# A change to a kernel

A Trainium2 kernel in Tile for eight cores. Each change is traced through the code before it is run; then its result is given, and at the end why.

## The inputs

From the reference program:

~~~python
D_MODEL = 1024
BATCH = 1
SEQ = 512
DEPTH = 2
DA_HEADS = 4
DA_QK_DIM = 64
DA_V_DIM = 2 * DA_QK_DIM
RET_HEADS = 4
RET_QK_DIM = 64
RET_V_DIM = 64
RET_CHUNK = 128
SC_WIDTH = 256
SC_GROUPS = 4
CONV_W = 3
D_FF = 2816
REL_BUCKETS = 32
REL_MAX_DIST = 128
ROPE_THETA = 10000.0
Q_BLOCK = 128
EPS = 1e-6
N_BRANCH = 3
DA_QK_W = DA_HEADS * 2 * DA_QK_DIM
DA_V_W = DA_HEADS * DA_V_DIM
RET_QK_W = RET_HEADS * RET_QK_DIM
RET_V_W = RET_HEADS * RET_V_DIM
IN_SPLITS = (DA_QK_W, DA_QK_W, DA_V_W,
             RET_QK_W, RET_QK_W, RET_V_W, RET_V_W,
             SC_WIDTH, SC_WIDTH, SC_WIDTH,
             N_BRANCH * D_MODEL)
IN_WIDTH = 2 * DA_QK_W + DA_V_W + 2 * RET_QK_W + 2 * RET_V_W + 3 * SC_WIDTH + N_BRANCH * D_MODEL
kernel_name = "hybrid_gated_diffattn_retention_shortconv"
_drawn_inputs = setup_float32
def setup_float32(seed: int = 0) -> dict:
    key = jax.random.key(0)
    ks = jax.random.split(key, 24)
    f32 = jnp.float32
    nrm = lambda k, shape, s: jax.random.normal(k, shape, f32) * s
    gain = lambda k, shape: 1.0 + 0.05 * jax.random.normal(k, shape, f32)
    return {
        "x": nrm(ks[0], (BATCH, SEQ, D_MODEL), 1.0),
        "rel_bias": nrm(ks[1], (REL_BUCKETS, DA_HEADS), 0.5),
        "norm_mix_g": gain(ks[2], (DEPTH, D_MODEL)),
        "w_in": nrm(ks[3], (DEPTH, D_MODEL, IN_WIDTH), D_MODEL ** -0.5),
        "b_gate": nrm(ks[4], (DEPTH, N_BRANCH * D_MODEL), 0.02),
        "da_q_norm_g": gain(ks[5], (DEPTH, DA_QK_DIM)),
        "da_k_norm_g": gain(ks[6], (DEPTH, DA_QK_DIM)),
        "da_lambda": nrm(ks[7], (DEPTH, 4, DA_QK_DIM), 0.1),
        "da_subln_g": gain(ks[8], (DEPTH, DA_V_DIM)),
        "ret_norm_g": gain(ks[9], (DEPTH, RET_V_DIM)),
        "sc_conv_w": nrm(ks[10], (DEPTH, CONV_W, SC_WIDTH), CONV_W ** -0.5),
        "sc_conv_b": nrm(ks[11], (DEPTH, SC_WIDTH), 0.02),
        "w_branch_da": nrm(ks[12], (DEPTH, DA_V_W, D_MODEL), DA_V_W ** -0.5),
        "w_branch_ret": nrm(ks[13], (DEPTH, RET_V_W, D_MODEL), RET_V_W ** -0.5),
        "w_branch_sc": nrm(ks[14], (DEPTH, SC_WIDTH, D_MODEL), SC_WIDTH ** -0.5),
        "w_out": nrm(ks[15], (DEPTH, D_MODEL, D_MODEL), 0.5 * D_MODEL ** -0.5),
        "norm_ffn_g": gain(ks[16], (DEPTH, D_MODEL)),
        "w_ffn_in": nrm(ks[17], (DEPTH, D_MODEL, 2 * D_FF), D_MODEL ** -0.5),
        "ffn_conv_w": nrm(ks[18], (DEPTH, CONV_W, D_FF), CONV_W ** -0.5),
        "ffn_conv_b": nrm(ks[19], (DEPTH, D_FF), 0.02),
        "w_ffn_out": nrm(ks[20], (DEPTH, D_FF, D_MODEL), 0.5 * D_FF ** -0.5),
    }
def setup_float32(seed=0):
    import zlib
    import numpy as np
    out = dict(_drawn_inputs(seed))
    spreads = {}
    factors = {'b_gate': 8.0,
     'da_q_norm_g': 3.538,
     'da_k_norm_g': 3.935,
     'da_subln_g': 3.94,
     'ret_norm_g': 4.405,
     'sc_conv_b': 7.136,
     'ffn_conv_b': 7.273}
    for name, (base, spread) in spreads.items():
        noise = np.random.default_rng([zlib.crc32(name.encode()), seed]).standard_normal(out[name].shape)
        drawn = base * np.exp(spread * noise) if base else spread * noise
        out[name] = __import__('jax').numpy.asarray(drawn.astype(out[name].dtype))
    for name, factor in factors.items():
        out[name] = (out[name] * factor).astype(out[name].dtype)
    return out
def setup_inputs():
    return {k: jnp.asarray(v).astype(jnp.bfloat16) for k, v in setup_float32(0).items()}
~~~

## The kernel

This version passes the check below. Parts that the changes do not touch are left out, as marked.

~~~python
import math
import numpy as np
import ml_dtypes
import concourse.bass as bass
from concourse import mybir
G8 = [list(range(8))]
AF = mybir.ActivationFunctionType
ALU = mybir.AluOpType
AX = mybir.AxisListType
BF = mybir.dt.bfloat16
F32 = mybir.dt.float32
HF = mybir.dt.float16
S, D, FF = 512, 1024, 2816
H = 2
TH = 4 // H
RW = 16 * TH
NG = 128 // RW
CW = D // NG
JB = CW // 128
NS = TH * 128
EW = 128 // NG
VW = 32 // NG
OW = EW + 2 * VW
EPS = 1e-6
PRIO = {
# ... lines 26 to 34 left out
    "rg": ((1.71, 8.1), (0.73, 5.62)),
    "sc": ((9.43, 4.09), (9.43, 4.09)),
    "ffn": ((10.46, 10.26), (10.46, 12.22)),
    "bulk": ((4.13, 7.38), (4.13, 6.83)),
    "gates": ((15.1, 8.74), (10.69, 8.74)),
}
FT = [(0, 128), (128, 128), (256, 96)]
def input_shard_spec():
    c8 = ("core_a", "core_b", "hbm")
    return {
        "rel_bias": (None, ("core_a", "core_b")),
        "sc_conv_w": (None, None, c8),
        "sc_conv_b": (None, c8),
        "ffn_conv_w": (None, None, c8),
        "ffn_conv_b": (None, c8),
        "w_ffn_out": (None, c8, None),
    }
def _bucket(n):
    nf = np.maximum(n, 1).astype(np.float32)
    large = 16 + (np.log(nf / np.float32(16)) / np.float32(math.log(8.0)) * np.float32(16)).astype(np.int32)
    return np.where(n < 16, n, np.minimum(large, 31))
# ... lines 56 to 81 left out
def kernel(tc, ins, outs):
    nc = tc.nc
    P, SP = nc.gpsimd, nc.sync
    class InOrder:
        def __init__(self, engine):
            self.engine, self.last = engine, None
        def __getattr__(self, name):
            f = getattr(self.engine, name)
            if name in ("dma_start", "partition_id"):
                return f
            def call(*args, **kw):
                inst = f(*args, **kw)
                if self.last is not None:
                    tc.add_manual_dep(inst.ins, self.last, mybir.DependencyInfo(mybir.DependencyClass.NoSync, mybir.DependencyReason.DATA), reason="issue order")
                self.last = inst.ins.name
                return inst
            return call
    V, A, T = InOrder(nc.vector), InOrder(nc.scalar), InOrder(nc.tensor)
    pid = SP.partition_id()
    tb = {k: nc.inline_tensor(v, name="tab_" + k) for k, v in _tables().items()}
    scratch = nc.dram_tensor("toep", [128, 640], BF)
    def coll(out, in_, kind, pat, stream, **sizes):
        with tc.collective(replica_groups=G8, shared_outs=[out], sems=1, stream=stream) as cc:
            (recv,) = cc.sems
            inc = cc.remote_dma_broadcast_einops(out, in_, remote_sem=recv, sizes=sizes or None, **{kind: pat})
            cc.wait_inc(recv, inc, acquire=[out])
    from contextlib import ExitStack
    with ExitStack() as es:
        cp = es.enter_context(tc.sbuf_pool(name="const", bufs=1))
# ... lines 111 to 118 left out
        xs = ap_.tile([64, D], BF, name="xs")
# ... lines 120 to 122 left out
        xr = [ap_.tile([128, CW], F32, name=f"xr{hf}") for hf in range(H)]
        idh = cp.tile([128, 128], HF, name="idh")
        A.dma_start(out=idh[:], in_=tb["idh"][:, :])
        vr = cp.tile([32, 128], BF, name="vr")
        A.dma_start(out=vr[0:16, :], in_=ins["norm_mix_g"].rearrange("l (k p) -> (l k) p", p=128))
        A.dma_start(out=vr[16:32, :], in_=ins["norm_ffn_g"].rearrange("l (k p) -> (l k) p", p=128))
        ones = cp.tile([1, 128], BF, name="ones")
        V.memset(ones[:], 1.0)
        mhalf = cp.tile([128, 8], F32, name="mhalf")
        V.memset(mhalf[:], -0.5)
        epsc = cp.tile([128, 1], F32, name="epsc")
        V.memset(epsc[:], EPS)
        warm = cp.tile([1, 1], F32, name="warm")
        A.preload_act_table_set("natural_log_exp_and_others")
        A.activation(warm[:], epsc[0:1, :], AF.Ln)
        idn = cp.tile([128, 128], BF, name="idn")
        V.tensor_copy(idn[:], idh[:])
        sel = cp.tile([128, 128], F32, name="sel")
        gcol = cp.tile([128, 32], F32, name="gcol")
        p_ = pt.tile([128, 512], BF, tag="tr", name="p_")
# ... lines 143 to 145 left out
        cs = cp.tile([128, 4, 128], HF, name="cs")
        dec = cp.tile([128, 512], BF, name="dec")
        qr = cp.tile([4, 64], BF, name="qr")
        scr = cp.tile([8, 32], BF, name="scr")
        fcr = cp.tile([8, 352], BF, name="fcr")
        lam_r = cp.tile([128, 2, 4, 64], BF, name="lam_r")
        bg = cp.tile([1, 2, 3, 128], BF, name="bg")
        gdaf = cp.tile([128, 2, 128], BF, name="gdaf")
        gref = cp.tile([128, 2, 64], BF, name="gref")
        rb = cp.tile([33, 1], BF, name="rb")
        oh = cp.tile([33, 640], BF, name="oh")
        rbb = cp.tile([33, 128], BF, name="rbb")
        tv = cp.tile([128, 640], BF, name="tv")
        Bt = cp.tile([128, 512], BF, name="Bt")
        qcol = cp.tile([64, 4], F32, name="qcol")
        qsc = cp.tile([128, 2], F32, name="qsc")
        sccol = cp.tile([32, 8], F32, name="sccol")
        fcol = cp.tile([128, 3, 8], F32, name="fcol")
        lp = cp.tile([128, 2, 2, 64], F32, name="lp")
        ls = cp.tile([128, 2, 2], F32, name="ls")
        nlam = cp.tile([128, 2], F32, name="nlam")
        gdas = cp.tile([128, 2, EW], F32, name="gdas")
        gres = cp.tile([128, 2, 2, VW], F32, name="gres")
        def consts_dma():
            V.memset(rb[32:33, :], -1e30)
            P.dma_start(out=rb[0:32, :], in_=ins["rel_bias"][:, :])
            P.dma_start(out=oh[:], in_=tb["oh"][:, :])
            P.dma_start(out=cs[:], in_=tb["cs"][:, :, :])
            P.dma_start(out=qr[0:2, :], in_=ins["da_q_norm_g"][:, :])
            P.dma_start(out=qr[2:4, :], in_=ins["da_k_norm_g"][:, :])
            P.dma_start(out=scr[0:6, :], in_=ins["sc_conv_w"].rearrange("l k c -> (l k) c"))
            P.dma_start(out=scr[6:8, :], in_=ins["sc_conv_b"][:, :])
        def consts_attn():
            V.tensor_copy(rbb[:], rb[:, 0:1].to_broadcast([33, 128]))
            pv = pb.tile([128, 2, 512], F32, tag="big", name="pv")
# ... lines 181 to 186 left out
            p_ = pt.tile([128, 512], BF, tag="tr", name="p_")
# ... lines 188 to 191 left out
            p_ = pt.tile([128, 512], BF, tag="tr", name="p_")
            T.transpose(p_[0:32, 0:8], scr[:], idn[0:8, 0:8])
            V.tensor_copy(sccol[:], p_[0:32, 0:8])
        def late_dma():
            SP.dma_start(out=fcr[0:6, :], in_=ins["ffn_conv_w"].rearrange("l k c -> (l k) c"))
            SP.dma_start(out=fcr[6:8, :], in_=ins["ffn_conv_b"][:, :])
            SP.dma_start(out=lam_r[:], in_=ins["da_lambda"].rearrange("l f d -> (l f d)").partition_broadcast(128).rearrange("p (l f d) -> p l f d", l=2, f=4))
            SP.dma_start(out=gdaf[:], in_=ins["da_subln_g"].rearrange("l d -> (l d)").partition_broadcast(128).rearrange("p (l d) -> p l d", l=2))
            SP.dma_start(out=gref[:], in_=ins["ret_norm_g"].rearrange("l d -> (l d)").partition_broadcast(128).rearrange("p (l d) -> p l d", l=2))
            SP.dma_start(out=sel[:], in_=tb["sel"][:, :])
        def consts_late():
            for i, (c0, cn) in enumerate(FT):
                yield "T", 0.1, {"acq": "tr"}
                p_ = pt.tile([128, 512], BF, tag="tr", name="p_")
# ... lines 206 to 222 left out
        gs = [ap_.tile([128, 2 + S], BF, name=f"gs{i}") for i in range(3)]
        for i in range(3):
            V.memset(gs[i][:, 0:2], 0.0)
        cx = ap_.tile([32, 2 + S], F32, name="cx")
        V.memset(cx[:, 0:2], 0.0)
        W = {}
        loads = []
        def load(out, in_, after=None):
            inst = SP.dma_start(out=out, in_=in_)
            if after:
                tc.add_manual_dep(inst.ins, after, mybir.DependencyInfo(mybir.DependencyClass.Sync, mybir.DependencyReason.DATA), reason="exchange first")
            depth = 3 if len(loads) > 23 else 7
            if len(loads) >= depth:
                tc.add_manual_dep(inst.ins, loads[-depth], mybir.DependencyInfo(mybir.DependencyClass.Sync, mybir.DependencyReason.DATA), reason="load depth")
            loads.append(inst.ins.name)
        def load_in(l, part, half=None):
            h = pid // 2
            if part == 0 and not half:
                W["in", l] = wp.tile([128, 8, 928], BF, tag="w_in", name="w_in")
# ... lines 242 to 257 left out
        def load_mid(l, part):
            if part == 0:
                wda = wp.tile([128, NG, D], BF, tag="w_da", name="w_da")
# ... lines 261 to 263 left out
                wre = wp.tile([8 * VW, NG, D], BF, tag="w_re", name="w_re")
# ... lines 265 to 267 left out
                wsc = wp.tile([128, 2, D], BF, tag="w_sc", name="w_sc")
                s = ins["w_branch_sc"][l].rearrange("(r w p) c -> r p w c", r=8, w=2)
                for r in range(8):
                    load(out=wsc[r * 16:(r + 1) * 16], in_=s[r])
                W["da", l], W["re", l], W["sc", l] = wda, wre, wsc
            else:
                wo = wp.tile([128, NG, JB, D], BF, tag="w_o", name="w_o")
# ... lines 275 to 280 left out
        def load_ffn(l):
            wf = wp.tile([128, 8, 704], BF, tag="w_f", name="w_f")
            src = ins["w_ffn_in"][l].rearrange("(k p) c -> p k c", p=128)
            for k in range(0, 8, 4):
                load(out=wf[:, k:k + 4, 0:352], in_=src[:, k:k + 4, bass.ds(pid * 352, 352)])
                load(out=wf[:, k:k + 4, 352:704], in_=src[:, k:k + 4, bass.ds(FF + pid * 352, 352)])
            w2 = wp.tile([128, 3, D], BF, tag="w_f2", name="w_f2")
            for i, (c0, cn) in enumerate(FT):
                load(out=w2[0:cn, i, :], in_=ins["w_ffn_out"][l, c0:c0 + cn, :])
            W["f", l], W["f2", l] = wf, w2
        HOP = {"T": 0.3, "V": 0.2, "A": 0.2, "P": 0.2}
        free = {"T": 0.0, "V": 0.0, "A": 0.0, "P": 0.0}
        slots = {"big": [0.0], "at": [0.0] * 3, "mx": [0.0], "tr": [0.0] * 2}
        done = {}
        tasks = []
        def prio(kind, l, hf):
            return PRIO[kind][l][hf]
        class Task:
            def __init__(self, key, gen, prio, at=0.0):
                self.key, self.gen, self.prio = key, gen, prio
                self.ready, self.engine = at, None
                self.ask = None
                self.step()
            def step(self):
                try:
                    self.ask = next(self.gen)
                except StopIteration:
                    self.ask = None
                    done[self.key] = self.ready
        def spawn(key, gen, prio, at=0.0):
            task = Task(key, gen, prio, at)
            if task.ask is not None:
                tasks.append(task)
            after(key) if task.ask is None else None
            return task
        clock = [0.0]
        TICK = 3.413
        columns = {}
        def pe_time(start, cost):
            now, left = start, cost / 0.5128
            while left > 1e-6:
                k = int(now / TICK)
                rate = 0.5128 if columns.get(k - 1, 0.0) >= 3.06 else 0.8333
                n = min(left, ((k + 1) * TICK - now) / rate + 1e-6)
                columns[k] = columns.get(k, 0.0) + n
                now += n * rate
                left -= n
            return now
        def drive():
            while tasks:
                best = None
                for n, task in enumerate(tasks):
                    ask = task.ask
                    if ask[0] == "W":
                        if any(k not in done for k in ask[1]):
                            continue
                        est = max([task.ready] + [done[k] + ask[2] for k in ask[1]])
                    else:
                        est = task.ready + (HOP[ask[0]] if ask[0] != task.engine else 0.0)
                        est = max(est, free[ask[0]])
                        if len(ask) > 2 and "acq" in ask[2]:
                            have = slots[ask[2]["acq"]]
                            if not have:
                                continue
                            est = max(est, min(have) + HOP["T"])
                    k = (est, task.prio, n)
                    if best is None or k < best[0]:
                        best = (k, task)
                (est, _, _), task = best
                ask = task.ask
                clock[0] = est
                if ask[0] == "W":
                    task.ready, task.engine = est, None
                    task.step()
                else:
                    opt = ask[2] if len(ask) > 2 else {}
                    if "acq" in opt:
                        have = slots[opt["acq"]]
                        have.remove(min(have))
                    end = pe_time(est, ask[1]) if ask[0] == "T" else est + ask[1]
                    free[ask[0]] = end
                    task.ready, task.engine = end, ask[0]
                    if "rel" in opt:
                        slots[opt["rel"]].append(end)
                    task.step()
                if task.ask is None:
                    tasks.remove(task)
                    after(task.key)
        hT = {}
        got = {}
        kv = {}
        frs = {}
        def gather(hf, hs, key):
            ht = ap_.tile([128, 8 * TH, 8, 16], HF, tag=f"hT{key}{hf}", name=f"hT{key}{hf}")
            with tc.collective(replica_groups=G8, shared_outs=[ht[:]], sems=2, stream=f"h{hf}") as cc:
                incs = []
                for recv, m in zip(cc.sems, (0, 4 * TH)):
                    incs.append(cc.remote_dma_broadcast_einops(ht[:, m:m + 4 * TH], hs[:, m:m + 4 * TH], remote_sem=recv, repeat="R p m a -> S p m R a"))
                for recv, inc, m in zip(cc.sems, incs, (0, 4 * TH)):
                    cc.wait_inc(recv, inc, acquire=[ht[:, m:m + 4 * TH]])
            return ht
        def first_norm():
            junk = wk.tile([64, 512], F32, tag="junk0", bufs=1, name="junk0")
            junk2 = wk.tile([64, 512], F32, tag="junk1", bufs=1, name="junk1")
            ss = sm.tile([128, 1], F32, tag="ss", name="ss")
            sv = sm.tile([128, 1], F32, tag="sv", name="sv")
            A.activation(junk[:, 0:512], xs[:, 0:512], AF.Square, scale=1.0 / 32, accum_out=ss[0:64])
            V.scalar_tensor_tensor(junk2[:], xs[:, 512:1024], 1.0 / D, xs[:, 512:1024], ALU.mult, ALU.mult, accum_out=sv[0:64])
            V.tensor_scalar(sv[0:64], sv[0:64], EPS, None, ALU.add)
            rs = sm.tile([128, 1], F32, tag="rs", name="rs")
            A.activation(rs[0:64], ss[0:64], AF.Ln, bias=sv[0:64])
            A.activation(rs[0:64], rs[0:64], AF.Exp, scale=-0.5)
            hb = wk.tile([64, D], HF, tag="hb0", bufs=1, name="hb0")
            A.preload_act_table_set("exp_and_others")
            V.tensor_scalar(hb[:], xs[:], rs[0:64], None, ALU.mult)
            tp = pt.tile([128, 512], HF, tag="tr", name="tp0")
            for j in range(8):
                T.transpose(tp[:, j * 64:(j + 1) * 64], hb[:, j * 128:(j + 1) * 128], idh[0:64, 0:64])
            for hf in range(H):
                if hf:
                    yield
                hs = wk.tile([128, 8, RW], HF, tag="hs", name="hs")
                V.tensor_tensor(
                    hs[:], tp[:].rearrange("p (k w) -> p k w", k=8)[:, :, hf * RW:(hf + 1) * RW],
                    gcol[:, 0:8].unsqueeze(2).to_broadcast([128, 8, RW]), ALU.mult,
                )
                hT["a", 0, hf] = gather(hf, hs[:].rearrange("p k (t a) -> p (k t) a", a=16), "a")
        def norm_and_gather(l, hf, gbase, key):
            x = xr[hf]
            yield "A", 0.4
            junk = wk.tile([128, CW], F32, tag="junk", name="junk")
            ss = sm.tile([128, 1], F32, tag="ss", name="ss")
            A.activation(junk[:], x[:], AF.Square, scale=1.0 / 32, accum_out=ss[:])
            yield "T", 0.25, {"acq": "tr"}
            pm = pt.tile([128, 512], F32, tag="tr", name="pm")
            T.matmul(pm[:, 0:1], lhsT=sel[:], rhs=ss[:], start=True, stop=True)
            yield "V", 0.07, {"rel": "tr"}
            ms = sm.tile([128, 1], F32, tag="ms", name="ms")
            V.tensor_scalar(ms[:], pm[:, 0:1], EPS, None, ALU.add)
            yield "P", 0.5
            rs = sm.tile([128, 1], F32, tag="rs", name="rs")
            P.tensor_tensor(rs[:], ms[:], mhalf[:, 0:1], ALU.pow)
            yield "V", 0.27
            hb = wk.tile([128, CW], HF, tag="hb", name="hb")
            V.tensor_scalar(hb[:], x[:], rs[:], None, ALU.mult)
            yield "T", 0.2, {"acq": "tr"}
            tp = pt.tile([128, 512], HF, tag="tr", name="tp")
            for j in range(JB):
                T.transpose(tp[:, j * 128:(j + 1) * 128], hb[:, j * 128:(j + 1) * 128], idh[:])
            yield "V", 0.34, {"rel": "tr"}
            hs = wk.tile([128, 8, RW], HF, tag="hs", name="hs")
            V.tensor_tensor(
                hs[:].rearrange("p (n j) w -> p j n w", n=NG),
                tp[:, 0:JB * 128].rearrange("p (j n w) -> p j n w", j=JB, n=NG),
                gcol[:, gbase:gbase + 8].rearrange("p (n j) -> p j n", n=NG).unsqueeze(3).to_broadcast([128, JB, NG, RW]),
                ALU.mult,
            )
            hT[key, l, hf] = gather(hf, hs[:].rearrange("p k (t a) -> p (k t) a", a=16), key)
        def h_rhs(ht, k):
            return ht[:, k * TH:(k + 1) * TH].rearrange("p t r a -> p (t r a)")
        def h_lhs(ht, k, t):
            return ht[:, k * TH + t].rearrange("p r a -> p (r a)")
        def bulk(l, hf):
            if l:
                yield "W", [("add", 0, hf)], 2.2
                yield "W", [("add", 0, hf), ("ffn", 0, 1)] + ([("bulk", 1, 0)] if hf else []), 0.0
            elif hf:
                yield "W", [("bulk", 0, 0)], 0.0
            w = W["in", l]
            ht = hT["a", l, hf]
            split = (l, hf) == (0, 1)
            tags = ("mx", "at") if split else ("big", None)
            prs = []
            order = [(t, k) for t in range(TH) for k in range(8)]
            if (l, hf) == (0, 0):
                order.sort(key=lambda tk: tk[1] // 4)
            if 1:
                for t, k in order:
                    if k % 2 == 0:
                        yield "T", 0.46, ({"acq": tags[t]} if k == 0 and tags[t] else {})
                    if (t, k) == (0, 0):
                        if hf == 0:
                            kv["k", l] = ap_.tile([128, S], HF, tag="kT", name="kT")
                            kv["v", l] = ap_.tile([128, 4, 160], BF, tag="vall", name="vall")
                        osd = wk.tile([128, NG, TH, OW], BF, tag="osd", name="osd")
                        got["osd", l, hf] = osd
                        if not split:
                            pr = pb.tile([128, 2, 512], F32, tag="big", name="pr")
                            prs = [(pr[:], 0, "big")]
                    if split and k == 0:
                        pr = (pa if t else px_).tile([128, 1, 512], F32, tag=tags[t], name="pr1")
                        prs.append((pr[:], t, tags[t]))
                    T.matmul(pr[:, 0 if split else t, 0:448], lhsT=h_lhs(ht, k, t), rhs=w[:, k, 0:448], start=k == 0, stop=k == 7)
            spawn(("qk", l, hf), qk_part(l, hf, prs, osd), prio("qk", l, hf), free["T"])
            yield "T", 1.05, {"acq": "at"}
            psc = pa.tile([128, 512], F32, tag="at", name="psc")
            for k in range(8):
                T.matmul(psc[0:96, 0:NS], lhsT=w[:, k, 448:544], rhs=h_rhs(ht, k), start=k == 0, stop=k == 7)
            spawn(("sc", l, hf), sc_part(l, hf, psc), prio("sc", l, hf), free["T"])
        def gates(l, hf):
            yield "W", [("bulk", l, hf)] + ([("gates", l, 0)] if hf else []), 0.0
            if (l, hf) == (0, 0):
                yield "W", [("gate weights",)], 0.0
            w = W["in", l]
            ht = hT["a", l, hf]
            osg = wk.tile([128, NG, TH, 3 * EW], BF, tag="osg", name="osg")
            for t in range(TH):
                for k in range(8):
                    if k % 2 == 0:
                        yield "T", 0.6 if k == 0 else 0.4, ({"acq": "at"} if k == 0 else {})
                    if k == 0:
                        pg = pa.tile([128, 512], F32, tag="at", name="pg")
                        T.matmul(pg[:, 0:384], lhsT=ones[:], rhs=bg[0:1, l].rearrange("p b c -> p (b c)"), start=True, stop=False)
                    T.matmul(pg[:, 0:384], lhsT=h_lhs(ht, k, t), rhs=w[:, k, 544:928], start=False, stop=k == 7)
                spawn(("gate", l, hf, t), gate_part(l, hf, osg, pg, t), prio("gate", l, hf), free["T"])
        def gate_part(l, hf, osg, pg, t):
            yield "A", 0.4, {"rel": "at"}
            A.activation(
                osg[:, :, t, :].rearrange("p n (b c) -> p n b c", b=3),
                pg[:, 0:384].rearrange("p (b n c) -> p n b c", b=3, n=NG), AF.Tanh, scale=0.5,
            )
            if t == TH - 1:
                yield "W", [("gate", l, hf, 0)], 0.0
                org = ap_.tile([128, 8, 3 * EW], BF, tag=f"org{hf}", name=f"org{hf}")
                coll(org[:], osg[:].rearrange("p n t c -> p (n t) c"), "rearrange", "R (S a) m c -> S (m a) R c", f"g{hf}", a=16)
                got["org", l, hf] = org
        def qk_part(l, hf, prs, osd):
            vall = kv["v", l]
            parts = [(pr[:, :, 0:256].rearrange("p t (x c) -> p t x c", x=2), pr, slice(t0, t0 + TH // len(prs))) for pr, t0, _ in prs]
            k_ = len(prs)
            d = lambda full: full / k_ + 0.1 * (k_ > 1)
            sq = wk.tile([128, TH, 2, 64], F32, tag="sq", name="sq")
            for qk, pr, ts in parts:
                yield "A", d(0.27)
                A.activation(sq[:, ts], qk[:, :, :, 0:64], AF.Square, scale=0.125)
            yield "V", 0.4
            ss = sm.tile([128, TH * 2], F32, tag="qss", name="qss")
            V.reduce_sum(ss[:].rearrange("p (t x) -> p t x", x=2), sq[:], axis=AX.X)
            V.tensor_scalar(ss[:], ss[:], EPS, None, ALU.add)
            yield "P", 0.0
            rs = sm.tile([128, TH * 2], F32, tag="qrs", name="qrs")
            P.tensor_tensor(rs[:], ss[:], mhalf[:, 0:TH * 2], ALU.pow)
            rt = wk.tile([128, TH, 32], F32, tag="rt", name="rt")
            for qk, pr, ts in parts:
                yield "A", d(0.32)
                A.copy(vall[:, hf * TH + ts.start:hf * TH + ts.stop, :], pr[:, :, 256:416])
                yield "A", d(0.1)
                A.activation(rt[:, ts], pr[:, :, 416:448], AF.Tanh, scale=0.5)
            qkb = wk.tile([128, TH, 2, 128], HF, tag="qkb", name="qkb")
            ct = cs[:, hf * TH:(hf + 1) * TH, :]
            ra = wk.tile([128, TH, 2, 64], F32, tag="ra", name="ra")
            rb_ = wk.tile([128, TH, 2, 64], F32, tag="rb_", name="rb_")
            for qk, pr, ts in parts:
                n = ts.stop - ts.start
                yield "V", d(0.34)
                V.tensor_tensor(ra[:, ts], qk[:, :, :, 64:128], ct[:, ts, 0:64].unsqueeze(2).to_broadcast([128, n, 2, 64]), ALU.mult)
                yield "V", d(0.4)
                V.tensor_tensor(rb_[:, ts, :, 0:32], qk[:, :, :, 96:128], ct[:, ts, 64:96].unsqueeze(2).to_broadcast([128, n, 2, 32]), ALU.mult)
                V.tensor_tensor(rb_[:, ts, :, 32:64], qk[:, :, :, 64:96], ct[:, ts, 96:128].unsqueeze(2).to_broadcast([128, n, 2, 32]), ALU.mult)
            for qk, pr, ts in parts:
                n = ts.stop - ts.start
                yield "V", d(0.34)
                V.tensor_tensor(
                    qkb[:, ts, :, 0:64], qk[:, :, :, 0:64],
                    rs[:].rearrange("p (t x) -> p t x", x=2)[:, ts].unsqueeze(3).to_broadcast([128, n, 2, 64]), ALU.mult,
                )
            yield "V", 0.34
            V.tensor_tensor(qkb[:, :, :, 64:128], ra[:], rb_[:], ALU.add)
            got["qkb", l, hf] = qkb
            spawn(("rg", l, hf), rg_part(osd, rt, prs), prio("rg", l, hf), free["V"])
        def rg_part(osd, rt, prs):
            for pr, t0, tag in prs:
                yield "V", 0.2 / len(prs), {"rel": tag}
                for t in range(TH // len(prs)):
                    V.scalar_tensor_tensor(
                        osd[:, :, t0 + t, EW + VW:EW + 2 * VW], rt[:, t0 + t, :].rearrange("p (n e) -> p n e", n=NG), 1.0,
                        pr[:, t, 416:448].rearrange("p (n e) -> p n e", n=NG), ALU.add, ALU.mult,
                    )
        def sc_part(l, hf, psc):
            scr3 = [wk.tile([32, NS], F32, tag=f"sc{n}", name=f"sc{n}") for n in range(3)]
            for n in (1, 2, 0):
                yield "A", 0.27, ({} if n else {"rel": "at"})
                A.copy(scr3[n][:], psc[n * 32:(n + 1) * 32, 0:NS])
            yield "V", 0.34
            o0 = hf * NS
            V.tensor_tensor(cx[:, 2 + o0:2 + o0 + NS], scr3[2][:], scr3[1][:], ALU.mult)
            yield "A", 0.27
            sy = wk.tile([32, NS], F32, tag="sy", name="sy")
            wc = lambda k: sccol[:, l * 3 + k:l * 3 + k + 1]
            A.activation(sy[:], cx[:, 2 + o0:2 + o0 + NS], AF.Identity, bias=sccol[:, 6 + l:7 + l], scale=wc(2))
            yield "V", 0.4
            V.scalar_tensor_tensor(sy[:], cx[:, 1 + o0:1 + o0 + NS], wc(1), sy[:], ALU.mult, ALU.add)
            yield "V", 0.4
            V.scalar_tensor_tensor(sy[:], cx[:, o0:o0 + NS], wc(0), sy[:], ALU.mult, ALU.add)
            yield "V", 0.4
            scs = wk.tile([32, 8, RW], BF, tag="scs", name="scs")
            for t in range(TH):
                V.tensor_tensor(
                    scs[:, :, t * 16:(t + 1) * 16],
                    scr3[0][:, t * 128:(t + 1) * 128].rearrange("p (s a) -> p s a", a=16),
                    sy[:, t * 128:(t + 1) * 128].rearrange("p (s a) -> p s a", a=16), ALU.mult,
                )
            scT = ap_.tile([128, 2, RW], BF, tag=f"scT{hf}", name=f"scT{hf}")
            coll(scT[:], scs[:], "rearrange", "R (w p) S c -> S (R p) w c", f"s{hf}", w=2)
            got["scT", l, hf] = scT
        def att(l, hf):
            yield "W", [("qk", l, hf)] + ([("kT", l, 0)] if hf else []), 0.0
            osd, qkb = got["osd", l, hf], got["qkb", l, hf]
            kT, vall = kv["k", l], kv["v", l]
            yield "T", 0.27, {"acq": "tr"}
            tq = pt.tile([128, 512], HF, tag="tr", name="tq")
            for x in range(2):
                for t in range(TH):
                    T.transpose(tq[:, x * NS + t * 128:x * NS + (t + 1) * 128], qkb[:, t, x, :], idh[:])
            yield "V", 0.26
            qT = wk.tile([128, NS], HF, tag="qT", name="qT")
            V.tensor_scalar(qT[:], tq[:, 0:NS], qsc[:, l:l + 1], None, ALU.mult)
            yield "A", 0.26, {"rel": "tr"}
            A.copy(kT[:, hf * NS:(hf + 1) * NS], tq[:, NS:2 * NS])
            done["kT", l, hf] = free["A"]
            rl = sm.tile([128, TH], F32, tag="rl", name="rl")
            po = {}
            for t in range(TH):
                spawn(("soft", l, hf, t), soft(l, hf, t, qT, kT, vall, rl, osd), prio("soft", l, hf), max(free["V"], free["A"]))
            rT = wk.tile([128, 4, NS], BF, tag="rT", name="rT")
            for j in range((hf + 1) * TH):
                t0 = max(0, j - hf * TH)
                n = NS - t0 * 128
                f0 = (hf * TH + t0 - j) * 128
                yield "T", n * 0.00052, {"acq": "at"}
                ps = pa.tile([128, 512], F32, tag="at", name="psr")
                T.matmul(ps[:, 0:n], lhsT=kT[64:128, j * 128:(j + 1) * 128], rhs=qT[64:128, t0 * 128:NS], start=True, stop=True)
                yield "V", 0.34 if n > 128 else 0.2, {"rel": "at"}
                V.tensor_tensor(rT[:, j, t0 * 128:NS], ps[:, 0:n], dec[:, f0:f0 + n], ALU.mult)
            yield "T", 0.1 + 0.1 * hf, {"acq": "at"}
            po = pa.tile([128, TH, 32], F32, tag="at", name="por")
            for t in range(TH):
                i = hf * TH + t
                for j in range(i + 1):
                    T.matmul(po[:, t, :], lhsT=rT[:, j, t * 128:(t + 1) * 128], rhs=vall[:, j, 128:160], start=j == 0, stop=j == i)
            yield "A", 0.15, {"rel": "at"}
            for t in range(TH):
                A.copy(osd[:, :, t, EW:EW + VW], po[:, t, :].rearrange("p (n e) -> p n e", n=NG))
            yield "W", [("soft", l, hf, 0), ("soft", l, hf, 1), ("rg", l, hf)], 0.0
            orx = ap_.tile([128, 8, OW], BF, tag=f"orx{hf}", name=f"orx{hf}")
            coll(orx[:], osd[:].rearrange("p n t c -> p (n t) c"), "rearrange", "R (S a) m c -> S (m a) R c", f"o{hf}", a=16)
            got["orx", l, hf] = orx
        def soft(l, hf, t, qT, kT, vall, rl, osd):
            i = hf * TH + t
            nk = (i + 1) * 128
            yield "T", 0.13 * (i + 1), {"acq": "at"}
            ps = pa.tile([128, 512], F32, tag="at", name="ps")
            T.matmul(ps[:, 0:nk], lhsT=idn[:], rhs=Bt[:, 512 - nk:512], start=True, stop=False)
            T.matmul(ps[:, 0:nk], lhsT=qT[0:64, t * 128:(t + 1) * 128], rhs=kT[0:64, 0:nk], start=False, stop=True)
            yield "V", 0.1 + 0.12 * (i + 1)
            nm = sm.tile([128, 1], F32, tag="nm", bufs=6, name="nm")
            V.tensor_reduce(nm[:], ps[:, 0:nk], axis=AX.X, op=ALU.max, negate=True)
            yield "A", 0.3 + 0.09 * (i + 1), {"rel": "at"}
            pe = wk.tile([128, 512], HF, tag="pe", bufs=4, name="pe")
            A.activation(pe[:, 0:nk], ps[:, 0:nk], AF.Exp, bias=nm[:], accum_out=rl[:, t:t + 1])
            yield "T", 0.07 * (i + 1), {"acq": "tr"}
            tp = pt.tile([128, 512], HF, tag="tr", name="tpe")
            for j in range(i + 1):
                T.transpose(tp[:, j * 128:(j + 1) * 128], pe[:, j * 128:(j + 1) * 128], idh[:])
            e = "V" if t == 0 else "A"
            yield e, 0.08 + 0.09 * (i + 1), {"rel": "tr"}
            pT = wk.tile([128, 512], HF, tag="pT", bufs=4, name="pT")
            if t == 0:
                V.tensor_copy(pT[:, 0:nk], tp[:, 0:nk])
            else:
                A.copy(pT[:, 0:nk], tp[:, 0:nk])
            yield "V", 0.06
            V.reciprocal(rl[:, t:t + 1], rl[:, t:t + 1])
            yield "T", 0.07 * (i + 1), {"acq": "at"}
            po = pa.tile([128, 128], F32, tag="at", name="po")
            for j in range(i + 1):
                T.matmul(po[:], lhsT=pT[:, j * 128:(j + 1) * 128], rhs=vall[:, j, 0:128], start=j == 0, stop=j == i)
            yield "V", 0.14, {"rel": "at"}
            V.tensor_scalar(osd[:, :, t, 0:EW], po[:].rearrange("p (n e) -> p n e", n=NG), rl[:, t:t + 1], None, ALU.mult)
        def mix(l, hf):
            yield "W", [("att", l, hf)], 1.8
            yield "W", [("late",)], 0.0
            orx = got["orx", l, hf]
            yield "A", 0.16
            o5 = orx[:].rearrange("p (h m) c -> p h m c", m=2)
            sr = wk.tile([128, 8, VW], F32, tag="osr", name="osr")
            A.activation(sr[:], orx[:, :, EW:EW + VW], AF.Square, scale=0.125)
            yield "V", 0.27
            a = wk.tile([128, 4, EW], F32, tag="oa", name="oa")
            V.scalar_tensor_tensor(a[:], o5[:, :, 1, 0:EW], nlam[:, l:l + 1], o5[:, :, 0, 0:EW], ALU.mult, ALU.add)
            yield "A", 0.2
            sq = wk.tile([128, 4, EW], F32, tag="osq", name="osq")
            ss = sm.tile([128, 8], F32, tag="oss", name="oss")
# ... lines 674 to 678 left out
            pm = pt.tile([128, 512], F32, tag="tr", name="pm2")
            T.matmul(pm[:, 0:8], lhsT=sel[:], rhs=ss[:], start=True, stop=True)
            yield "V", 0.07, {"rel": "tr"}
            ms = sm.tile([128, 8], F32, tag="oms", name="oms")
            V.tensor_scalar(ms[:], pm[:, 0:8], EPS, None, ALU.add)
            yield "P", 0.0
            rs = sm.tile([128, 8], F32, tag="ors", name="ors")
            P.tensor_tensor(rs[:], ms[:], mhalf[:], ALU.pow)
            powered = free["P"] + 1.65
            yield "V", 0.5
            V.tensor_tensor(a[:], a[:], gdas[:, l, :].unsqueeze(1).to_broadcast([128, 4, EW]), ALU.mult)
            rg = wk.tile([128, 4, 2 * VW], F32, tag="org", name="org")
# ... lines 691 to 694 left out
            V.tensor_tensor(rg[:].rearrange("p h (m c) -> p (h m) c", m=2), rg[:].rearrange("p h (m c) -> p (h m) c", m=2), orx[:, :, EW + VW:EW + 2 * VW], ALU.mult)
            done["pow", l, hf] = powered
            yield "W", [("pow", l, hf)], 0.0
            yield "W", [("sc", l, hf), ("gate", l, hf, 1)], 2.3
            yield "V", 0.34
            an = wk.tile([128, 4, EW], HF, tag="oan", name="oan")
            V.tensor_tensor(an[:], a[:], rs[:, 0:4].unsqueeze(2).to_broadcast([128, 4, EW]), ALU.mult)
            rn = wk.tile([128, 4, 2 * VW], HF, tag="orn", name="orn")
            V.tensor_tensor(rn[:], rg[:], rs[:, 4:8].unsqueeze(2).to_broadcast([128, 4, 2 * VW]), ALU.mult)
            yield "T", 0.2, {"acq": "tr"}
            tp = pt.tile([128, 512], HF, tag="tr", name="tpo")
            T.transpose(tp[:, 0:128], an[:].rearrange("p h e -> p (h e)"), idh[:])
            T.transpose(tp[0:8 * VW, 128:256], rn[:].rearrange("p h e -> p (h e)"), idh[:])
            def wsel(w, k, n):
                return w[:, k, :].rearrange("p (r n c) -> p n r c", n=NG, c=EW)[:, n]
            yield "V", 0.14
            oT = wk.tile([128, 2, 128], HF, tag="oT", name="oT")
            V.tensor_copy(oT[:, 0, :], tp[:, 0:128])
            A.copy(oT[0:8 * VW, 1, :], tp[0:8 * VW, 128:256])
            slots["tr"].append(free["V"])
            free["A"] = max(free["A"], free["V"]) + 0.1
            yield "T", 0.4, {"acq": "tr"}
            scT = got["scT", l, hf]
            z2 = pt.tile([128, 512], F32, tag="tr", name="z2")
            for k in range(2):
                for n in range(NG):
                    T.matmul(z2[n * RW:(n + 1) * RW, 0:CW], lhsT=scT[:, k, :], rhs=wsel(W["sc", l], k, n), start=k == 0, stop=k == 1)
            gt = got["org", l, hf][:].rearrange("p r (b c) -> p r b c", b=3)
            y = [wk.tile([128, CW], HF, tag=f"y{b}", name=f"y{b}") for b in range(3)]
# ... lines 724 to 728 left out
            zz = px_.tile([128, 2, 256], F32, tag="mx", name="zz")
# ... lines 730 to 744 left out
            tp = pt.tile([128, 512], F32, tag="tr", name="tpy")
# ... lines 746 to 749 left out
            yT = wk.tile([128, JB, 128], BF, tag="yT", name="yT")
            V.tensor_copy(yT[:].rearrange("p j w -> p (j w)"), tp[:, 0:JB * 128])
            yield "T", 1.2, {"acq": "mx"}
            px = px_.tile([128, 512], F32, tag="mx", name="px")
# ... lines 754 to 761 left out
            V.scalar_tensor_tensor(xr[hf][:], px[:, 0:CW], 0.5, xr[hf][:], ALU.mult, ALU.add)
            yield from norm_and_gather(l, hf, 16 + l * 8, "b")
        def ffn(l, hf):
            yield "W", [("mix", l, hf)], 2.2
            yield "W", [("gates", l, 1)] + ([("ffn", l, 0)] if hf else []), 0.0
            wf, w2 = W["f", l], W["f2", l]
            ht = hT["b", l, hf]
            aT = wk.tile([128, 3, NS], BF, tag="aT", name="aT")
            for i, (c0, cn) in enumerate(FT):
                gu = []
                for x, base in ((0, 0), (1, 352)):
                    for k in range(8):
                        if k % 4 == 0:
                            yield "T", 0.53, ({"acq": "at"} if k == 0 else {})
                        if k == 0:
                            pu = pa.tile([128, 512], F32, tag="at", name=f"gu{x}")
                            gu.append(pu)
                        T.matmul(pu[0:cn, 0:NS], lhsT=wf[:, k, base + c0:base + c0 + cn], rhs=h_rhs(ht, k), start=k == 0, stop=k == 7)
                    if x == 0:
                        box = {}
                        spawn(("conv", l, hf, i), conv(l, hf, i, gu[0], box), prio("conv", l, hf), free["T"])
                spawn(("act", l, hf, i), swish(l, hf, i, gu[1], box, aT), prio("act", l, hf), free["T"])
            yield "W", [("act", l, hf, 1)], 0.0
            fs = wk.tile([128, NG, TH, CW], BF, tag="fs", name="fs")
            pfs = []
            def out_mm(t, x, i):
                c0, cn = FT[i]
                T.matmul(pfs[t * 2 + x], lhsT=aT[0:cn, i, t * 128:(t + 1) * 128], rhs=w2[0:cn, i, x * 512:(x + 1) * 512], start=i == 0, stop=i == 2)
            for t in range(TH):
                for x in range(2):
                    yield "T", 0.53, {"acq": "at" if t else "big"} if (t or not x) else {}
                    if t == 0 and x == 0:
                        pf = pb.tile([128, 2, 512], F32, tag="big", name="pf")
                        pf0 = pf[:]
                    if t == 1:
                        pf = pa.tile([128, 512], F32, tag="at", name="pfx")
                    pfs.append(pf[:] if t else pf[:, x, :])
                    out_mm(t, x, 0)
                    out_mm(t, x, 1)
            yield "W", [("act", l, hf, 2)], 0.0
            for t in range(TH):
                for x in range(2):
                    yield "T", 0.27
                    out_mm(t, x, 2)
                    if t:
                        spawn(("pf", l, hf, x), evac(fs, pfs[2 + x], x), prio("pf", l, hf), free["T"])
                    elif x:
                        spawn(("pf", l, hf, 2), evac(fs, pf0, 2), prio("pf", l, hf), free["T"])
            yield "W", [("pf", l, hf, x) for x in range(3)], 0.0
            fr = ap_.tile([128, 8, CW], BF, tag=f"fr{hf}", name=f"fr{hf}")
            coll(fr[:], fs[:].rearrange("p n t c -> p (n t) c"), "rearrange", "R (S a) m c -> S (m a) R c", f"f{hf}", a=16)
            frs[hf] = fr
        def evac(fs, pf, x):
            h2 = NG // 2
            if x == 2:
                yield "V", 1.13, {"rel": "big"}
                V.tensor_copy(fs[:, :, 0, :], pf.rearrange("p x (n c) -> p (x n) c", n=h2))
            else:
                yield "A", 0.5, {"rel": "at"}
                A.copy(fs[:, x * h2:(x + 1) * h2, 1, :], pf.rearrange("p (n c) -> p n c", n=h2))
        def conv(l, hf, i, gu, box):
            cn = FT[i][1]
            o0 = hf * NS
            g = gs[i]
            fc = lambda k: fcol[0:cn, i, l * 3 + k:l * 3 + k + 1]
            yield "A", 0.27
            A.copy(g[0:cn, 2 + o0:2 + o0 + NS], gu[0:cn, 0:NS])
            yield "A", 0.4, {"rel": "at"}
            cv = wk.tile([128, NS], F32, tag="cv", name="cv")
            box["cv"] = cv
            A.activation(cv[0:cn, :], gu[0:cn, 0:NS], AF.Identity, bias=fcol[0:cn, i, 6 + l:7 + l], scale=fc(2))
            yield "V", 0.34
            V.scalar_tensor_tensor(cv[0:cn, :], g[0:cn, 1 + o0:1 + o0 + NS], fc(1), cv[0:cn, :], ALU.mult, ALU.add)
            yield "V", 0.34
            V.scalar_tensor_tensor(cv[0:cn, :], g[0:cn, o0:o0 + NS], fc(0), cv[0:cn, :], ALU.mult, ALU.add)
            yield "A", 0.3
            th = wk.tile([128, NS], F32, tag="th", name="th")
            A.activation(th[0:cn, :], cv[0:cn, :], AF.Tanh)
            yield "V", 0.34
            V.scalar_tensor_tensor(th[0:cn, :], th[0:cn, :], 1.0, cv[0:cn, :], ALU.add, ALU.mult)
            box["th"] = th
        def swish(l, hf, i, gu, box, aT):
            cn = FT[i][1]
            yield "W", [("conv", l, hf, i)], 0.0
            yield "V", 0.34, {"rel": "at"}
            V.tensor_tensor(aT[0:cn, i, :], gu[0:cn, 0:NS], box["th"][0:cn, :], ALU.mult)
        def ffn_add(l, hf):
            yield "W", [("ffn", l, hf)], 3.3
            fr = frs[hf]
            yield "T", 1.05, {"acq": "mx"}
            px = px_.tile([128, 512], F32, tag="mx", name="pxf")
            for r in range(8):
                T.matmul(px[:, 0:CW], lhsT=idn[:], rhs=fr[:, r, :], start=r == 0, stop=r == 7)
            yield "V", 0.34, {"rel": "mx"}
            if l == 0:
                V.tensor_tensor(xr[hf][:], px[:, 0:CW], xr[hf][:], ALU.add)
                yield from norm_and_gather(1, hf, 8, "a")
            else:
                final(hf, px)
        o7 = outs[0][0].rearrange("(t p) (n c) -> t p n c", t=4, n=NG)
        def final(hf, px):
            xo = wk.tile([128, CW], BF, tag="xo", name="xo")
            V.tensor_tensor(xo[:], px[:, 0:CW], xr[hf][:], ALU.add)
            fin = ap_.tile([128, 8, CW], BF, tag=f"fr{hf}", name=f"fin{hf}")
            h2 = NG // 2
            with tc.collective(replica_groups=G8, shared_outs=[fin[:]], sems=2, stream=f"f{hf}") as cc:
                incs = []
                for x, recv in enumerate(cc.sems):
                    incs.append(cc.remote_dma_broadcast_einops(
                        fin[:, x * h2 * TH:(x + 1) * h2 * TH], xo[x * 64:(x + 1) * 64], remote_sem=recv, sizes=dict(a=16), repeat="R (m a) c -> S (R a) m c"))
                for x, (recv, inc) in enumerate(zip(cc.sems, incs)):
                    cc.wait_inc(recv, inc, acquire=[fin[:, x * h2 * TH:(x + 1) * h2 * TH]])
            for x in range(2):
                for t in range(TH):
                    (A if t else SP).dma_start(
                        out=o7[hf * TH + t, :, x * h2:(x + 1) * h2],
                        in_=fin[:, x * h2 * TH:(x + 1) * h2 * TH].rearrange("p (n t) c -> t p n c", t=TH)[t],
                    )
        def load_rows():
            for hf in range(H):
                px = px_.tile([128, 512], F32, tag="mx", name="px0")
                for n in range(NG):
                    T.matmul(px[n * RW:(n + 1) * RW, 0:CW], lhsT=idn[0:64, hf * RW:(hf + 1) * RW], rhs=xs[:, n * CW:(n + 1) * CW], start=True, stop=True)
                V.tensor_copy(xr[hf][:], px[:, 0:CW])
        def after(key):
            if key == ("bulk", 0, 0):
                load_mid(0, 0)
                load_mid(0, 1)
                load_ffn(0)
                spawn(("late",), consts_late(), 3.5, 14.0)
            elif key == ("gates", 0, 1):
                load_in(1, 0)
                load_in(1, 1)
            elif key == ("mix", 0, 1):
                load_mid(1, 0)
                load_mid(1, 1)
            elif key == ("ffn", 0, 1):
                load_ffn(1)
        consts_dma()
        load_in(0, 0, 0)
        norm = first_norm()
        next(norm)
        load_in(0, 0, 4)
        SP.dma_start(out=bg[0:1], in_=ins["b_gate"].rearrange("l (b s c) -> s l b c", b=3, s=8)[bass.ds(pid, 1)])
        load_in(0, 1)
        SP.dma_start(out=dec[:], in_=tb["dec"][bass.ds(pid // 2, 1)])
        consts_attn()
        load_rows()
        next(norm, None)
        late_dma()
        for l in range(2):
            for hf in range(H):
                spawn(("bulk", l, hf), bulk(l, hf), prio("bulk", l, hf))
                spawn(("gates", l, hf), gates(l, hf), prio("gates", l, hf))
                spawn(("att", l, hf), att(l, hf), prio("att", l, hf))
                spawn(("mix", l, hf), mix(l, hf), prio("mix", l, hf))
                spawn(("ffn", l, hf), ffn(l, hf), prio("ffn", l, hf))
                spawn(("add", l, hf), ffn_add(l, hf), prio("add", l, hf))
        done["gate weights",] = 11.0
        drive()
~~~

## The check

Each version is built for the chip and then run in the instruction-level simulator with its race detector on. The run must end, and the outputs must be finite and agree with the reference within bounds. A version can fail by a data race, a semaphore race, a deadlock, NaN or inf, wrong values, a read of memory that it has not written, or a refusal by the build. The simulator fills memory that was never written with NaN and refuses most reads of bytes that still belong to an earlier tile. Tile gives a tile its slot at its first write; tiles of one tag take their slots in the order in which the code first writes them, while other ready work may be reordered; a deadlock over slots is found when the kernel is built. The race detector takes semaphore waits and drains, with what follows from them, as order. Queue order serves between TensorE's matmuls and transposes, except in the row-tile case below; on another engine it does not order a compute instruction's write after an earlier compute instruction's read, whatever the distance. It also counts as data races, when nothing orders them, two engines on one PSUM bank and 32-partition quadrant, reads included; two matmuls from different row tiles of one tiling mode into one bank and quadrant; and two Pool instructions in which different Q7 cores both read or both write the same 16 partitions, the cores being counted from each operand's start partition. A wait on an engine's compute instruction covers its earlier compute instructions. Most reads of SBUF or PSUM bytes last written under another tensor's name are refused, padding included.

## Change 1, to the kernel above

~~~diff
--- before.py
+++ after.py
@@ -472,6 +472,14 @@
                         prs.append((pr[:], t, tags[t]))
                     T.matmul(pr[:, 0 if split else t, 0:448], lhsT=h_lhs(ht, k, t), rhs=w[:, k, 0:448], start=k == 0, stop=k == 7)
             spawn(("qk", l, hf), qk_part(l, hf, prs, osd), prio("qk", l, hf), free["T"])
+            if (l, hf) == (0, 0):
+                spawn(("psc", 0, 0), psc_part(l, hf), prio("sc", l, hf), free["T"])
+            else:
+                yield from psc_part(l, hf)
+        def psc_part(l, hf):
+            w, ht = W["in", l], hT["a", l, hf]
+            if (l, hf) == (0, 0):
+                yield "W", [("psc weights",), ("bulk", 0, 1)], 0.0
             yield "T", 1.05, {"acq": "at"}
             psc = pa.tile([128, 512], F32, tag="at", name="psc")
             for k in range(8):
@@ -564,6 +572,9 @@
             yield "V", 0.34
             o0 = hf * NS
             V.tensor_tensor(cx[:, 2 + o0:2 + o0 + NS], scr3[2][:], scr3[1][:], ALU.mult)
+            done["cx", l, hf] = free["V"]
+            if hf:
+                yield "W", [("cx", l, 0)], 0.0
             yield "A", 0.27
             sy = wk.tile([32, NS], F32, tag="sy", name="sy")
             wc = lambda k: sccol[:, l * 3 + k:l * 3 + k + 1]
@@ -918,4 +929,5 @@
                 spawn(("ffn", l, hf), ffn(l, hf), prio("ffn", l, hf))
                 spawn(("add", l, hf), ffn_add(l, hf), prio("add", l, hf))
         done["gate weights",] = 11.0
+        done["psc weights",] = 7.0
         drive()
~~~

### Trace

1. Hunks in order.
 - `bulk`: for (0,0) the psc work becomes its own task `("psc", 0, 0)`; otherwise `yield from psc_part(l, hf)`. Touches the PSUM tag `at` (3 slots), `W["in", l]`, `hT["a", l, hf]`.
 - `psc_part`: new generator; for (0,0) it waits on `("psc weights",)` and `("bulk", 0, 1)`.
 - `sc_part`: sets `done["cx", l, hf]`; for hf=1 waits on `("cx", l, 0)`. Touches `cx` and the tags `sc0..sc2`, `sy`, `scs`.
 - Tail: `done["psc weights",] = 7.0`.

2. Names first. `spawn` builds a Task whose constructor steps the generator: `w, ht = W["in", l], hT["a", l, hf]` runs at once. `load_in(0, 0, 0)` and `first_norm` ran before `drive()`, so both entries exist. `prio("sc", 0, 0)` is 9.43. `("psc weights",)` is set before `drive()`. The last psc trip still spawns `("sc", l, hf)`, so the key `mix` needs is still produced.

3. Can the model's waits form a cycle? The psc(0,0) task needs bulk(0,1). That task waits only on `("bulk", 0, 0)`, which now finishes after its last `pr` matmul. bulk(0,1) takes `mx` and `at`, then `yield from psc_part(0, 1)`, whose condition is false, so no wait. It ends after spawning sc(0,1). psc(0,0) then runs and spawns sc(0,0). sc(0,1) waits on `("cx", 0, 0)`, set inside sc(0,0) with no wait before it. The chain is linear.

4. Could `at` be exhausted by tasks waiting for psc(0,0)? sc(0,1) gives its slot back at `A.copy` with n=0, before the cx wait. bulk(0,1)'s `at` half goes back in `rg_part`, which depends on qk only. `soft`, `gates` and `att` hold `at` only to their own evacuations. ffn(0,0), which holds several, starts after mix(0,0), which already requires sc(0,0). So a slot always returns.

5. The convolution boundary. For hf=1, o0=256: its product goes to columns 258..513; taps read columns 257..512 and 256..511. Columns 256 and 257 come from hf=0, which writes 2..257. The emission order is now reversed, so without care hf=1 would read columns that nothing has written. The added `yield "W", [("cx", l, 0)]` stands before both taps, and `done["cx"]` is set right after the hf=0 `V.tensor_tensor` is emitted. So the write precedes the reads in code order on V, and Tile supplies the semaphores. hf=1's early write touches disjoint columns.

6. In layer 1, sc(1,0) overwrites columns 2..257, of which sc(0,1) read 256 and 257. The write is emitted after those reads. sc(1,1) waits on `("cx", 1, 0)`, and bulk(1,1) follows bulk(1,0).

7. Scratch tiles while sc(0,1) is parked: its `scr3[0]` lives until the final multiply, yet sc(0,0) must first-write a second `sc0`, `sc1`, `sc2`. With one slot this would be a build deadlock: A's copy into `sc0` for hf=0 would wait for hf=1's last read, emitted later, which needs an `A.activation` that `InOrder` puts behind that copy. The `wk` pool line is left out. However, `junk0` and `hb0` pass `bufs=1` explicitly on `wk`, which points to a default above one. Two live copies fit two slots. `sy` and `scs` of hf=1 are first written only after the wait, in the usual sequential manner.

8. Tile lifetimes. psc(0,0) reads `hTa0` and `w_in` later. The next `hTa0` follows add(0,0), downstream of sc(0,0). The next `w_in` comes from `after(("gates", 0, 1))`, which may be emitted before psc(0,0), since gates has priority 8.74 against 9.43 on a tie. Does SP then wait for psc while psc waits for SP? psc reads the old `w_in`, whose loads were all issued before `drive()`, and `ht`, already gathered. Its `at` slot is freed by A and V. Should one slot be shared, SP merely waits; no edge returns. The slot count is not printed.

9. `after(("bulk", 0, 0))` fires earlier, so the middle loads are queued earlier; they still follow the layer-0 w_in loads on SP and use fresh tiles.

10. Exchanges: `s0` may now follow `s1`. They have separate streams, semaphores and `scT{hf}` tags, and every core builds the same order. `got["scT", 0, 0]` is set before sc(0,0) finishes, and mix waits for it. The psc matmuls are unchanged, with operands, shape [96, 256] and start/stop as before; Tile orders bank reuse.

11. No fault survives. The riskiest new access is hf=1's tap on columns 256 and 257, closed by `yield "W", [("cx", l, 0)], 0.0`. The residual doubt is the unprinted `wk` slot count of step 7, which would give a deadlock. The forecast is a pass.

Verdict before the run: it passes the check (chance of passing: 87 in 100).

### Result

The version passed the check.

## Why change 1 passed

A near version read memory that it had not written, or went out of bounds:

~~~text
concourse.bass_interp.WorkerFailure: Worker process crashed during simulation: 1 (exit code 1), 2 (exit code 1), 3 (exit code 1), 4 (exit code 1), 5 (exit code 1), 6 (exit code 1), 7 (exit code 1), 8 (exit code 1)
Worker 1 raised RuntimeError: Attempt to read data for sbuf tensor cx_180 (id: 44) accessed memory that's partially uninitialized
(The other workers' errors are in this exception's `raised`, and on stderr.)
~~~

From that version to this one:

~~~diff
--- before.py
+++ after.py
@@ -573,4 +573,7 @@
             o0 = hf * NS
             V.tensor_tensor(cx[:, 2 + o0:2 + o0 + NS], scr3[2][:], scr3[1][:], ALU.mult)
+            done["cx", l, hf] = free["V"]
+            if hf:
+                yield "W", [("cx", l, 0)], 0.0
             yield "A", 0.27
             sy = wk.tile([32, NS], F32, tag="sy", name="sy")
~~~

The change lets the second half's short-convolution run ahead of the first half's: the psc task for (0, 0) now waits on `("bulk", 0, 1)`, and `bulk(0, 1)` ends only after it has spawned its own `sc_part`. With o0 = 256, that part's taps read `cx[:, 1 + o0:1 + o0 + NS]` and `cx[:, o0:o0 + NS]`, columns 257 to 512 and 256 to 511. Columns 256 and 257 are written only by the first half, whose product goes to columns 2 to 257.

Tile derives dependencies from the order in which the code emits accesses, so a tap emitted before that product has no writer to wait for. The line that keeps it right is `yield "W", [("cx", l, 0)], 0.0`, with `done["cx", l, hf] = free["V"]` set just after the product is emitted.

The near version differs by exactly those three lines. Its message names `cx_180` as "partially uninitialized", which fits the first tap emitted, columns 257 to 512, with 255 written columns and column 257 unwritten; the message does not print the columns, so that split is likely. In the original kernel, `bulk(0, 0)` spawned its `sc_part` before it finished, and `bulk(0, 1)` waited for it.

On a chip. No chip run of this version is shown, and a pass in the simulator leaves that open.

The trace in hindsight. The forecast was right. Step 5 decided it: columns 256 and 257, and the wait before both taps; the near version's message confirms that hazard.

Steps 7 and 8 rested on pool lines that are left out; in step 7, "points to a default above one" was a guess from `bufs=1` on `junk0` and `hb0`. The pass settles that no slot deadlock arises on `sc0`, `sc1` and `sc2`, without printing the count. It also settles, for the simulator, the doubts about `at` slots and about the exchange order of `s0` and `s1`.

To carry over. When a change moves one chunk of a causal convolution behind the next, check which boundary columns the later chunk reads and that the emission of their write is forced before the taps, since Tile's dependencies follow the order in which accesses are emitted.
